# A change to a kernel

A Trainium2 kernel in raw Bass. Each change is traced through the code before it is run; then its result is given, and at the end why.

## The inputs

From the reference program:

~~~python
D_MODEL = 1024
BATCH = 1
SEQ = 512
DEPTH = 2
GRID_W = 64
CTX_LEN = 256
N_MIXERS = 2
N_FNET_LAYERS = (DEPTH + 1) // 2
N_RWKV_LAYERS = DEPTH // 2
N_VRES_LAYERS = N_RWKV_LAYERS - 1
FNET_GROUPS = 4
FNET_GROUP_DIM = D_MODEL // FNET_GROUPS
HEAD_SIZE = 64
N_HEADS = D_MODEL // HEAD_SIZE
D_DECAY_LORA = 64
D_AAA_LORA = 64
D_MV_LORA = 32
D_GATE_LORA = 128
N_DIRS = 2
N_EXPERTS = 16
D_EXPERT = 1024
CAPACITY_FACTOR = 2
NORM_EPS = 1e-6
LNX_EPS = 64e-5
CHUNK = 128
D_MIX = D_MODEL
GMLP_HEADS = 4
GMLP_HEAD_DIM = 64
GMLP_W = GMLP_HEADS * GMLP_HEAD_DIM
SSD_HEADS = 6
SSD_HEAD_DIM = 64
SSD_W = SSD_HEADS * SSD_HEAD_DIM
SSD_GROUPS = 2
SSD_STATE = 64
SSD_CONV = 4
SSD_XBC = SSD_W + 2 * SSD_GROUPS * SSD_STATE
MLA_HEADS = 6
MLA_NOPE = 64
MLA_ROPE = 32
MLA_V = 64
MLA_W = MLA_HEADS * MLA_V
MLA_Q_RANK = 384
MLA_KV_RANK = 256
ROPE_BASE = 10000.0
D_FF = 4 * D_MODEL
EPS = 1e-6
IN_WIDTHS = (2 * GMLP_W, SSD_W, SSD_XBC, SSD_HEADS, MLA_Q_RANK, MLA_KV_RANK, MLA_ROPE)
def setup_inputs(seed=0):
    out = dict(first_inputs(seed))
    for name, value in second_inputs(seed + 1).items():
        if name != "x":
            out[name + "_2"] = value
    return out
def setup_inputs(seed=0):
    import zlib
    import numpy as np
    out = dict(_drawn_inputs(seed))
    spreads = {}
    factors = {'ada_b': 3.055,
     'fnet_bo': 8.0,
     'rw_w1': 3.51,
     'rw_w2': 3.481,
     'rw_lnx_b': 8.0,
     'gmlp_v_norm_g_2': 8.0,
     'gmlp_b_s_2': 8.0,
     'ssd_conv_b_2': 2.832,
     'ssd_norm_g_2': 4.084,
     'mla_q_norm_g_2': 8.0,
     'mla_kv_norm_g_2': 8.0,
     'final_norm_g_2': 2.816}
    for name, (base, spread) in spreads.items():
        noise = np.random.default_rng([zlib.crc32(name.encode()), seed]).standard_normal(out[name].shape)
        drawn = base * np.exp(spread * noise) if base else spread * noise
        out[name] = __import__('jax').numpy.asarray(drawn.astype(out[name].dtype))
    for name, factor in factors.items():
        out[name] = (out[name] * factor).astype(out[name].dtype)
    return out
~~~

## The kernel

This version passes the check below. Parts that the changes do not touch are left out, as marked.

~~~python
import math
from contextlib import ExitStack
import numpy as np
import concourse.bass as bass
from concourse import mybir
F32 = mybir.dt.float32
F32R = mybir.dt.float32r
ALU = mybir.AluOpType
ACT = mybir.ActivationFunctionType
AX = mybir.AxisListType.X
P = 128
D = 1024
KT = D // P
# ... lines 14 to 31 left out
    off, at = 0, {}
# ... lines 33 to 37 left out
        at[name] = off
# ... lines 39 to 105 left out
def build(nc, a, out, table):
    marks = {}
    ctx = ExitStack()
    with ctx:
# ... lines 110 to 131 left out
        SCRW = 22900
        scr, scr_r = both("scr", [P, SCRW])
        ps = ctx.enter_context(nc.psum_tensor("ps", [P, 8, 512], F32))
        dram = {s: nc.dram_tensor(f"st_{s}", (P, KT, TA), F32).ap() for s in STREAMS}
        values_dram = nc.dram_tensor("st_v", (TA, D), F32).ap()
        def S(off, *dims, of=scr):
            n = int(np.prod(dims))
            assert off + n <= SCRW, (off, dims)
            t = of[:, off:off + n]
            if len(dims) == 2:
                return t.rearrange("p (a b) -> p a b", b=dims[1])
            if len(dims) == 3:
                return t.rearrange("p (a b c) -> p a b c", b=dims[1], c=dims[2])
            if len(dims) == 4:
                return t.rearrange("p (a b c d) -> p a b c d", b=dims[1], c=dims[2], d=dims[3])
            return t
# ... lines 148 to 170 left out
        tensor_done, vector_done, scalar_done, pool_done = (sems[e] for e in "TVAG")
# ... lines 172 to 174 left out
        def did(e, ins, name=None, by=1):
            count[e] += by
            if name is not None:
                assert name not in marks, name
                marks[name] = (e, count[e])
        def at(step):
            e, v = table.get(step, ("T", 1)) if not table else table[step]
            return sems[e], v
        def later(eng, step):
            e, v = table.get(step, ("T", 1)) if not table else table[step]
            fresh = waited.get((eng.engine, e), 0) < v
            if fresh:
                waited[eng.engine, e] = v
            return fresh
# ... lines 189 to 202 left out
        def bank(pe, key):
            while nbank[0] % 8 in pinned:
                nbank[0] += 1
            b = nbank[0] % 8
            nbank[0] += 1
            if owner[b] is not None:
                if later(pe, "free." + owner[b]):
                    pe.wait_ge(*at("free." + owner[b]))
            owner[b] = key
            marks["bank." + key] = ("bank", b)
            return ps[:, b, :]
# ... lines 214 to 219 left out
        def weight(pe, name, of=ring):
# ... lines 221 to 224 left out
            return of[0:min(P, rows), s, 0:n * cols].rearrange("p (k c) -> p k c", c=cols)
# ... lines 226 to 288 left out
        V, A_, T_, G_ = "V", "A", "T", "G"
# ... lines 290 to 293 left out
        def residual_scalar(act, tag, segs, norm, tiles=range(KT)):
            w = sum(s[1] for s in segs)
            if norm in SQUARES:
                for m in tiles:
# ... lines 298 to 303 left out
                    if norm in HIGH:
                        if later(act, f"{norm}.u{m}"):
                            act.wait_ge(*at(f"{norm}.u{m}"))
                        did(A_, act.activation(HHI[:, m, :], H[:, m, 0:TX], ACT.Copy).then_inc(scalar_done, 1), f"{HIGH[norm]}hh{m}")
# ... lines 308 to 336 left out
        def root_scalar(act, tag, segs):
            rs = small_rs
            for s0, sn in segs:
                t = tile(act, f"{tag}.ss{s0}")
                did(A_, act.activation(rs[:, s0:s0 + sn], t[:, 0:sn], ACT.Sqrt if tag in ADA_OF else ACT.Abs_reciprocal_sqrt, bias=eps[:, 0:1], scale=1.0 / D).then_inc(scalar_done, 1), f"free.{tag}.ss{s0}")
# ... lines 342 to 365 left out
        def low_vector(dve, norm, m):
# ... lines 367 to 369 left out
            did(V, dve.tensor_tensor(H_r[:, m, 0:TX], H[:, m, 0:TX], HHI[:, m, :].bitcast(F32), ALU.subtract).then_inc(vector_done, 1), f"{t0}hl{m}")
# ... lines 371 to 376 left out
        def mean_vector(dve, norm, to, tmp=None):
            t = tile(dve, f"{norm}.ss0")
            if norm == "n20":
                did(V, dve.tensor_scalar(tmp, t, 1.0 / D, EPS, ALU.mult, ALU.add).then_inc(vector_done, 1), f"free.{norm}.ss0")
                t = tile(dve, f"{norm}.ss1")
                did(V, dve.tensor_scalar(to, t, 1.0 / D, None, ALU.mult).then_inc(vector_done, 1), f"free.{norm}.ss1")
                dve.wait_ge(*own(dve, V))
                did(V, dve.scalar_tensor_tensor(to, tmp, EPS, to, ALU.mult, ALU.add).then_inc(vector_done, 1))
            else:
                did(V, dve.tensor_scalar(to, t, 1.0 / D, EPS, ALU.mult, ALU.add).then_inc(vector_done, 1), f"free.{norm}.ss0")
# ... lines 387 to 443 left out
        def ada_copy(act, b):
# ... lines 445 to 448 left out
            did(A_, act.activation(AP_[:, b % 2, :], t[:, 0:256], ACT.Copy).then_inc(scalar_done, 1), f"adc.{b}")
# ... lines 450 to 525 left out
        def fnet_tensor(pe):
# ... lines 527 to 540 left out
            for s0, sn, tts in ((TX, TC, (4, 5)), (0, TX, (0, 1, 2, 3))):
                def table_of(n, cs):
                    return DFT_T[:, n, cs * TX:cs * TX + TX] if s0 == 0 else DFT_TC[:, n, cs * TC:cs * TC + TC]
                for tt in tts:
# ... lines 545 to 548 left out
                for n, tt in enumerate(tts):
                    ins = pe.matmul(b[:, 0:sn], ZH[:, tt, :], table_of(n, 0), start=n == 0, stop=n == len(tts) - 1)
                did(T_, ins.then_inc(tensor_done, 1), f"fh.{s0}")
                for g in range(4):
                    b = bank(pe, f"f2.{g}.{s0}")
                    for cs in range(2):
                        for n, tt in enumerate(tts):
                            ins = pe.matmul(b[:, 0:sn], Z[:, tt, g, cs * P:cs * P + P], table_of(n, cs),
                                            start=cs == 0 and n == 0, stop=cs == 1 and n == len(tts) - 1)
                    did(T_, ins.then_inc(tensor_done, 1), f"f2.{g}.{s0}")
                    ada_tensor(pe, ADA_F2[0] + (0 if s0 else 4) + g)
            linear_tensor(pe, "fo", "fwo", lambda k, s0, sn: H[:, k, s0:s0 + sn], SEGS, lambda k: f"fy.{k}",
                          between=lambda n: ada_tensor(pe, ADA_FO[0] + n))
        def fnet_scalar(act):
            if later(act, "fz"):
                act.wait_ge(*at("fz"))
            for tt in range(6):
                for gg in range(2):
                    if gg:
                        t = tile(act, f"f1.{tt}.{gg}").rearrange("p (g c) -> p g c", c=256)
                        for lo, hi in ((0, P), (P + 1, 2 * P)):
                            did(A_, act.activation(Z[:, tt, 2:4, lo:hi], t[:, :, lo:hi], ACT.Copy).then_inc(scalar_done, 1))
                        did(A_, act.activation(ZH[:, tt, 64:P].rearrange("p (g c) -> p g c", c=32)[:, :, 0:1], t[:, :, P:P + 1],
                                               ACT.Copy).then_inc(scalar_done, 1), f"free.f1.{tt}.{gg}")
                    if (2 * tt + gg) % 3 < 2:
                        ada_scalar(act, ADA_F1[0] + (2 * tt + gg) // 3 * 2 + (2 * tt + gg) % 3)
            for s0, sn in (SEGS[1], SEGS[0]):
                y = YH[1 if s0 else 0]
                t = tile(act, f"fh.{s0}")
                did(A_, act.activation(y, t[:, 0:sn], ACT.Copy).then_inc(scalar_done, 1), f"free.fh.{s0}")
                for g in range(4):
                    if g % 2:
                        t = tile(act, f"f2.{g}.{s0}")
                        did(A_, act.activation(H[:, 2 * g + 1, s0 + 1:s0 + sn], t[:, sn - 1:0:-1], ACT.Copy).then_inc(scalar_done, 1))
                        did(A_, act.activation(H[:, 2 * g + 1, s0:s0 + 1], t[:, 0:1], ACT.Copy).then_inc(scalar_done, 1))
                        did(A_, act.activation(H[:, 2 * g, s0:s0 + sn], t[:, 0:sn], ACT.Copy).then_inc(scalar_done, 1), f"free.f2.{g}.{s0}")
                        act.wait_ge(*own(act, A_))
                        did(A_, act.activation(H[0:1, 2 * g + 1, s0:s0 + sn], y[32 * g:32 * g + 1, :], ACT.Copy).then_inc(scalar_done, 1))
                        if s0 == 0:
                            marks[f"fy.{2 * g}"] = marks[f"fy.{2 * g + 1}"] = (A_, count[A_])
                    ada_scalar(act, ADA_F2[0] + (0 if s0 else 4) + g)
            for b in range(*ADA_FO):
                ada_scalar(act, b)
        def fnet_vector(dve):
            did(V, dve.memset(Z[:, :, :, P:P + 1].rearrange("p t g c -> p (t g) c"), 0.0).then_inc(vector_done, 1))
            did(V, dve.memset(ZH[:, :, :], 0.0).then_inc(vector_done, 1), "fz")
            dve.wait_ge(*own(dve, V))
            for tt in range(6):
                t = tile(dve, f"f1.{tt}.0").rearrange("p (g c) -> p g c", c=256)
                for lo, hi in ((0, P), (P + 1, 2 * P)):
                    did(V, dve.tensor_copy(Z[:, tt, 0:2, lo:hi], t[:, :, lo:hi]).then_inc(vector_done, 1))
                did(V, dve.tensor_copy(ZH[:, tt, 0:64].rearrange("p (g c) -> p g c", c=32)[:, :, 0:1], t[:, :, P:P + 1]).then_inc(vector_done, 1),
                    f"free.f1.{tt}.0")
            for s0, sn in (SEGS[1], SEGS[0]):
                for g in (0, 2):
                    t = tile(dve, f"f2.{g}.{s0}")
                    did(V, dve.tensor_copy(H[:, 2 * g + 1, s0 + 1:s0 + sn], t[:, sn - 1:0:-1]).then_inc(vector_done, 1))
                    did(V, dve.tensor_copy(H[:, 2 * g + 1, s0:s0 + 1], t[:, 0:1]).then_inc(vector_done, 1))
                    did(V, dve.tensor_copy(H[:, 2 * g, s0:s0 + sn], t[:, 0:sn]).then_inc(vector_done, 1), f"free.f2.{g}.{s0}")
                    if later(dve, f"free.fh.{s0}"):
                        dve.wait_ge(*at(f"free.fh.{s0}"))
                    dve.wait_ge(*own(dve, V))
                    did(V, dve.tensor_copy(H[0:1, 2 * g + 1, s0:s0 + sn], YH[1 if s0 else 0][32 * g:32 * g + 1, :]).then_inc(vector_done, 1))
                    if s0 == 0:
                        marks[f"fy.{2 * g}"] = marks[f"fy.{2 * g + 1}"] = (V, count[V])
            bo = vec[:, VEC["fnet_bo"]:VEC["fnet_bo"] + 8].unsqueeze(2).to_broadcast([P, KT, 2])
            gate_vector(dve, 0, 0)
            did(V, dve.tensor_tensor(fb, ada[:, 0, 16:24, :], bo, ALU.mult).then_inc(vector_done, 1))
            dve.wait_ge(*own(dve, V))
            for k in range(KT):
                for i, (s0, sn) in enumerate(SEGS):
                    did(V, dve.tensor_scalar(X[:, k, s0:s0 + sn], X[:, k, s0:s0 + sn], fb[:, k, i:i + 1], None, ALU.add).then_inc(vector_done, 1))
            dve.wait_ge(*own(dve, V))
            residual_vector(dve, "fo", SEGS, (0, 0))
        HT = S(0, 6, D)
        YSX = S(6144, 8, D)
        YSC = S(14336, 4, D)
# ... lines 626 to 631 stand in the diff
        POST = S(21600, 6, NE)
        HDX = S(21696, 512)
        HIX = S(22208, 4, P)
        MX = S(22720, 8)
        M8 = scr[0:NE, 22728:22736]
        RANK = scr[0:NE, 19200 + TA:19200 + 2 * TA]
        POSM = scr[32:32 + NE, 20736:20736 + TA]
        SMX = S(0, 8, TX)
        SMC = S(4096, 4, TC)
        AB = S(5120, 2, 512)
        sel = S(19200, 12, P)
        def XS(q):
            return H[:, :, :].rearrange("p k t -> p (k t)")[:, 3072 * q:3072 * q + 3072].rearrange(
                "p (k e c) -> p k e c", k=KT, c=96)
        def moe_segs(i):
            return SEGS if i == 0 else XSEG
        def experts_tensor(pe, i, gather, spread):
            def product(nm, e, stat_x, stat_c):
                bx = bank(pe, f"{nm}x{i}.{e}")
                bc = bank(pe, f"{nm}c{i}.{e}") if i == 0 else None
                for half in range(2):
                    ks = range(4 * half, 4 * half + 4)
                    for k in ks:
                        if nm != "d":
                            if later(pe, f"free.xs{i}.{e // 4}.{k}"):
                                pe.wait_ge(*at(f"free.xs{i}.{e // 4}.{k}"))
                        for n in range(2):
                            w = weight(pe, f"w{nm}{i}.{e}.{half}.{n}")
                            ins = pe.matmul(bx[64 * n:64 * n + 64, :], stat_x(k), w[:, k % 4, :], start=k == 0, stop=k == KT - 1)
                    for k in ks if i == 0 else ():
                        for n in range(4):
                            w = weight(pe, f"w{nm}{i}.{e}.{half}.{n // 2}")
                            o = 256 * (n % 2)
                            ins = pe.matmul(bc[32 * n:32 * n + 32, 0:256], stat_c(k), w[:, k % 4, o:o + 256],
                                            start=k == 0, stop=k == KT - 1)
                    if half == 0:
                        did(T_, ins.then_inc(tensor_done, 1))
                        for n in range(2):
                            marks[f"wf.w{nm}{i}.{e}.0.{n}"] = (T_, count[T_])
                did(T_, ins.then_inc(tensor_done, 1), f"{nm}x{i}.{e}")
                marks[f"{nm}c{i}.{e}"] = (T_, count[T_])
                for n in range(2):
                    marks[f"wf.w{nm}{i}.{e}.1.{n}"] = (T_, count[T_])
            def turn(e):
                if later(pe, f"hd{i}.{e}"):
                    pe.wait_ge(*at(f"hd{i}.{e}"))
                b = bank(pe, f"hx{i}.{e}")
                for f in range(4):
                    ins = pe.transpose(b[:, f * P:f * P + P], HDX[:, f * P:f * P + P], ident[:, :])
                did(T_, ins.then_inc(tensor_done, 1), f"hx{i}.{e}")
                if i == 0:
                    b = bank(pe, f"hc{i}.{e}")
                    for f in range(2):
                        ins = pe.transpose(b[:, f * P:f * P + P], HDC[:, f * P:f * P + P], ident[:, :])
                    did(T_, ins.then_inc(tensor_done, 1), f"hc{i}.{e}")
            def second(e):
                if later(pe, f"hi{i}.{e}"):
                    pe.wait_ge(*at(f"hi{i}.{e}"))
                product("d", e, lambda f: HIX[:, f % 4, 64 * (f // 4):64 * (f // 4) + 64],
                        lambda f: HIC[:, f % 2, 32 * (f // 2):32 * (f // 2) + 32])
            for e in range(NE):
                xs = XS((e // 4) % 2)
                def first(nm):
                    product(nm, e, lambda k: xs[:, k, e % 4, 0:64], lambda k: xs[:, k, e % 4, 64:96])
                if e:
                    turn(e - 1)
                first("g")
                if e:
                    second(e - 1)
                first("u")
                if e % 4 == 0 and e < 12:
                    gather(e // 4 + 1)
                if e >= 12:
                    spread(e - 12)
            turn(NE - 1)
            second(NE - 1)
        def experts_scalar(act, i, spread):
            def turned(e):
                t = tile(act, f"hx{i}.{e}")
                if e:
                    if later(act, f"dx{i}.{e - 1}"):
                        act.wait_ge(*at(f"dx{i}.{e - 1}"))
                did(A_, act.activation(HIX[:, :, :].rearrange("p f c -> p (f c)"), t, ACT.Copy).then_inc(scalar_done, 1), f"free.hx{i}.{e}")
                if i == 0:
                    t = tile(act, f"hc{i}.{e}")
                    did(A_, act.activation(HIC[:, :, :].rearrange("p f c -> p (f c)"), t[:, 0:256], ACT.Copy).then_inc(scalar_done, 1), f"free.hc{i}.{e}")
                marks[f"hi{i}.{e}"] = (A_, count[A_])
            def out(e):
                t = tile(act, f"dx{i}.{e}")
                for n in range(2):
                    o = 64 * (e % 2)
                    did(A_, act.activation(YSX[o:o + 64, e // 2, 512 * n:512 * n + 512], t[64 * n:64 * n + 64, :], ACT.Copy).then_inc(scalar_done, 1))
                marks[f"free.dx{i}.{e}"] = (A_, count[A_])
                if i == 0:
                    t = tile(act, f"dc{i}.{e}")
                    o = 32 * (e % 4)
                    for n in range(4):
# ... lines 729 to 734 stand in the diff
                t = tile(act, f"gx{i}.{e}")
                did(A_, act.activation(HDX, t, ACT.Silu).then_inc(scalar_done, 1), f"free.gx{i}.{e}")
                if i == 0:
                    t = tile(act, f"gc{i}.{e}")
                    did(A_, act.activation(HDC, t[:, 0:256], ACT.Silu).then_inc(scalar_done, 1), f"free.gc{i}.{e}")
                if e:
                    out(e - 1)
                if e >= 12:
                    spread(e - 12)
            turned(NE - 1)
            out(NE - 1)
            marks[f"ys{i}"] = (A_, count[A_])
        def experts_vector(dve, i, onehot, take, spread):
# ... lines 748 to 753 stand in the diff
                did(V, dve.tensor_tensor(HDX, t, HDX, ALU.mult).then_inc(vector_done, 1), f"free.ux{i}.{e}")
                if i == 0:
                    t = tile(dve, f"uc{i}.{e}")
                    if later(dve, f"free.gc{i}.{e}"):
                        dve.wait_ge(*at(f"free.gc{i}.{e}"))
                    did(V, dve.tensor_tensor(HDC, t[:, 0:256], HDC, ALU.mult).then_inc(vector_done, 1), f"free.uc{i}.{e}")
                marks[f"hd{i}.{e}"] = (V, count[V])
                if e % 4 == 0 and e < 12:
                    take(e // 4 + 1)
                if e >= 12:
                    spread(e - 12)
        def spread_items(i, part):
            n = 2 if i == 1 else 3
            for j in range(n * part, n * part + n):
                yield (j, "", j) if j < 8 else (j, "c", j - 8)
        def moe_tensor(pe, i):
            segs = moe_segs(i)
            ntt = 6 if i == 0 else 4
            w = weight(pe, f"router{i}")
            b = bank(pe, f"rt{i}")
            for tt in range(ntt):
                for k in range(KT):
                    if later(pe, f"m{i}.h{k}"):
                        pe.wait_ge(*at(f"m{i}.h{k}"))
                    ins = pe.matmul(b[:, tt * NE:tt * NE + NE], H[:, k, tt * P:tt * P + P], w[:, k, :],
                                    start=k == 0, stop=k == KT - 1)
            did(T_, ins.then_inc(tensor_done, 1), f"rt{i}")
            marks[f"wf.router{i}"] = (T_, count[T_])
            for tt in range(ntt):
                for half in range(2):
                    b = bank(pe, f"ht{i}.{tt}.{half}")
                    for k in range(4):
                        ins = pe.transpose(b[:, k * P:k * P + P], H[:, 4 * half + k, tt * P:tt * P + P], ident[:, :])
                    did(T_, ins.then_inc(tensor_done, 1), f"ht{i}.{tt}.{half}")
            if later(pe, f"aff{i}"):
                pe.wait_ge(*at(f"aff{i}"))
            for n, (s0, sn) in enumerate(segs):
                b = bank(pe, f"at{i}.{s0}")
                for tt in range(sn // P):
                    ins = pe.transpose(b[0:NE, tt * P:tt * P + P], AFF[:, s0 // P + tt, :], ident[:, :])
                did(T_, ins.then_inc(tensor_done, 1), f"at{i}.{s0}")
            if i == 0:
                for b in range(*ADA_TOPK):
                    ada_tensor(pe, b, b == ADA_TOPK[1] - 1)
            if later(pe, f"posm{i}"):
                pe.wait_ge(*at(f"posm{i}"))
            b = bank(pe, f"pt{i}")
            for tt in range(ntt):
                ins = pe.transpose(b[:, tt * NE:tt * NE + NE], POSM[:, tt * P:tt * P + P],
                                   ident[32:32 + NE, 32:32 + NE])
            did(T_, ins.then_inc(tensor_done, 1), f"pt{i}")
            def gather(q):
                if later(pe, f"gm{i}.{q}"):
                    pe.wait_ge(*at(f"gm{i}.{q}"))
# ... lines 808 to 813 stand in the diff
                        ins = pe.matmul(b[:, 0:256], HT[:, tt, k * P:k * P + P], GM[:, tt, :], start=tt == 0, stop=tt == 3)
                    if i == 0:
                        for tt in (4, 5):
                            ins = pe.matmul(b[:, 256:384], HT[:, tt, k * P:k * P + P], GM[:, tt, 0:128],
                                            start=tt == 4, stop=tt == 5)
                    did(T_, ins.then_inc(tensor_done, 1), f"xs{i}.{q}.{k}")
            gather(0)
            def spread(part):
                if later(pe, f"sel{i}"):
                    pe.wait_ge(*at(f"sel{i}"))
                for n, pre, j in spread_items(i, part):
                    w, s0 = (TX, 0) if pre == "" else (TC, TX)
                    for nm, src, r in (("pb", POSM, 32), ("ab", AT, 0)):
                        b = bank(pe, f"{nm}{i}.{pre}{j}")
                        did(T_, pe.matmul(b[:, 0:w], sel[r:r + NE, n, :], src[:, s0:s0 + w], start=True, stop=True).then_inc(tensor_done, 1), f"{nm}{i}.{pre}{j}")
            experts_tensor(pe, i, gather, spread)
            if later(pe, f"ys{i}"):
                pe.wait_ge(*at(f"ys{i}"))
            for m in range(KT):
                for s0, sn in segs:
                    b = bank(pe, f"mo{i}.{m}.{s0}")
                    ys, sm, nj, pre = (YSX, SMX, 8, "") if s0 == 0 else (YSC, SMC, 4, "c")
                    for j in range(nj):
                        if later(pe, f"free.pb{i}.{pre}{j}"):
                            pe.wait_ge(*at(f"free.pb{i}.{pre}{j}"))
                        ins = pe.matmul(b[:, 0:sn], ys[:, j, m * P:m * P + P], sm[:, j, :], start=j == 0, stop=j == nj - 1)
                    did(T_, ins.then_inc(tensor_done, 1), f"mo{i}.{m}.{s0}")
        def moe_scalar(act, i):
            ntt = 6 if i == 0 else 4
            if later(act, f"lg{i}"):
                act.wait_ge(*at(f"lg{i}"))
            did(A_, act.activation(AFF[:, 0:ntt, :], AFF[:, 0:ntt, :], ACT.Exp).then_inc(scalar_done, 1), f"ex{i}")
            for tt in range(ntt):
                for half in range(2):
                    t = tile(act, f"ht{i}.{tt}.{half}")
                    did(A_, act.activation(HT[:, tt, 512 * half:512 * half + 512], t, ACT.Copy).then_inc(scalar_done, 1), f"free.ht{i}.{tt}.{half}")
            for s0, sn in moe_segs(i):
                t = tile(act, f"at{i}.{s0}")
                did(A_, act.activation(AT[:, s0:s0 + sn], t[0:NE, 0:sn], ACT.Copy).then_inc(scalar_done, 1), f"free.at{i}.{s0}")
            if i == 0:
                for b in range(*ADA_TOPK):
                    ada_scalar(act, b, b == ADA_TOPK[1] - 1)
            def spread(part):
                for n, pre, j in spread_items(i, part):
                    w = TX if pre == "" else TC
                    t = tile(act, f"ab{i}.{pre}{j}")
                    if n >= 2:
                        if later(act, f"free.pb{i}.{'' if n - 2 < 8 else 'c'}{n - 2 if n - 2 < 8 else n - 10}"):
                            act.wait_ge(*at(f"free.pb{i}.{'' if n - 2 < 8 else 'c'}{n - 2 if n - 2 < 8 else n - 10}"))
                    did(A_, act.activation(AB[:, n % 2, 0:w], t[:, 0:w], ACT.Copy).then_inc(scalar_done, 1), f"free.ab{i}.{pre}{j}")
            experts_scalar(act, i, spread)
            residual_scalar(act, f"mo{i}", moe_segs(i), NEXT[f"moe{i}"])
        def moe_vector(dve, i):
            segs = moe_segs(i)
            ntt = 6 if i == 0 else 4
            w = TA if i == 0 else TX
            t = tile(dve, f"rt{i}")[:, 0:ntt * NE].rearrange("p (t e) -> p t e", e=NE)
            did(V, dve.tensor_reduce(MX[:, 0:ntt], t, AX, ALU.max).then_inc(vector_done, 1))
            dve.wait_ge(*own(dve, V))
            did(V, dve.tensor_tensor(AFF[:, 0:ntt, :], t, MX[:, 0:ntt].unsqueeze(2).to_broadcast([P, ntt, NE]),
                                     ALU.subtract).then_inc(vector_done, 1), f"lg{i}")
            marks[f"free.rt{i}"] = marks[f"lg{i}"]
            if later(dve, f"ex{i}"):
                dve.wait_ge(*at(f"ex{i}"))
            did(V, dve.tensor_reduce(MX[:, 0:ntt], AFF[:, 0:ntt, :], AX, ALU.add).then_inc(vector_done, 1))
            dve.wait_ge(*own(dve, V))
            did(V, dve.reciprocal(MX[:, 0:ntt], MX[:, 0:ntt]).then_inc(vector_done, 1))
            dve.wait_ge(*own(dve, V))
            did(V, dve.tensor_tensor(AFF[:, 0:ntt, :], AFF[:, 0:ntt, :],
                                     MX[:, 0:ntt].unsqueeze(2).to_broadcast([P, ntt, NE]), ALU.mult).then_inc(vector_done, 1), f"aff{i}")
            for s0, sn in segs:
                if later(dve, f"free.at{i}.{s0}"):
                    dve.wait_ge(*at(f"free.at{i}.{s0}"))
                did(V, dve.tensor_copy(WORK[:, s0:s0 + sn], AT[:, s0:s0 + sn]).then_inc(vector_done, 1))
                dve.wait_ge(*own(dve, V))
                for r in range(2 * sn // NE // 8):
                    did(V, dve.max(M8, WORK[:, s0:s0 + sn]).then_inc(vector_done, 1))
                    dve.wait_ge(*own(dve, V))
                    did(V, dve.match_replace(WORK[:, s0:s0 + sn], M8, WORK[:, s0:s0 + sn], -1.0).then_inc(vector_done, 1))
                    dve.wait_ge(*own(dve, V))
            did(V, dve.tensor_scalar(WORK[:, 0:w], WORK[:, 0:w], 0.0, None, ALU.is_lt).then_inc(vector_done, 1))
            dve.wait_ge(*own(dve, V))
            for s0, sn in segs:
                did(V, dve.tensor_tensor_scan(RANK[:, s0:s0 + sn], ones[0:NE, 0:1].to_broadcast([NE, sn]),
                                              WORK[:, s0:s0 + sn], 0.0, ALU.mult, ALU.add).then_inc(vector_done, 1))
            dve.wait_ge(*own(dve, V))
            did(V, dve.tensor_tensor(RANK[:, 0:w], RANK[:, 0:w], WORK[:, 0:w], ALU.mult).then_inc(vector_done, 1))
            dve.wait_ge(*own(dve, V))
            did(V, dve.tensor_scalar(POSM[:, 0:w], RANK[:, 0:w], -1.0, None, ALU.add).then_inc(vector_done, 1), f"posm{i}")
            t = tile(dve, f"pt{i}")
            did(V, dve.tensor_copy(POST[:, 0:ntt, :], t[:, 0:ntt * NE].rearrange("p (t e) -> p t e", e=NE)).then_inc(vector_done, 1), f"free.pt{i}")
            dve.wait_ge(*own(dve, V))
            def onehot(q):
                if q:
                    if later(dve, f"xs{i}.{q - 1}.{KT - 1}"):
                        dve.wait_ge(*at(f"xs{i}.{q - 1}.{KT - 1}"))
# ... lines 910 to 916 stand in the diff
            def take(q):
                xs = XS(q % 2)
                if q >= 2:
                    if later(dve, f"ux{i}.{4 * (q - 2) + 3}"):
                        dve.wait_ge(*at(f"ux{i}.{4 * (q - 2) + 3}"))
                else:
                    if later(dve, f"ht{i}.{ntt - 1}.1"):
                        dve.wait_ge(*at(f"ht{i}.{ntt - 1}.1"))
                for k in range(KT):
                    t = tile(dve, f"xs{i}.{q}.{k}")
                    did(V, dve.tensor_copy(xs[:, k, :, 0:64], t[:, 0:256].rearrange("p (e c) -> p e c", c=64)).then_inc(vector_done, 1), None if i == 0 else f"free.xs{i}.{q}.{k}")
                    if i == 0:
                        did(V, dve.tensor_copy(xs[:, k, :, 64:96], t[:, 256:384].rearrange("p (e c) -> p e c", c=32)).then_inc(vector_done, 1), f"free.xs{i}.{q}.{k}")
            onehot(0)
            take(0)
            def spread(part):
                for n, pre, j in spread_items(i, part):
                    sn, sm = (TX, SMX) if pre == "" else (TC, SMC)
                    t = tile(dve, f"pb{i}.{pre}{j}")
                    if later(dve, f"free.ab{i}.{pre}{j}"):
                        dve.wait_ge(*at(f"free.ab{i}.{pre}{j}"))
                    did(V, dve.scalar_tensor_tensor(sm[:, j, :], t[:, 0:sn], col("iop", 0 if pre == "" else 1),
                                                    AB[:, n % 2, 0:sn], ALU.is_equal, ALU.mult).then_inc(vector_done, 1), f"free.pb{i}.{pre}{j}")
            experts_vector(dve, i, onehot, take, spread)
            residual_vector(dve, f"mo{i}", segs, (i, 1), NEXT[f"moe{i}"])
        def moe_pool(pool, i):
            if later(pool, f"xs{i}.3.{KT - 1}"):
                pool.wait_ge(*at(f"xs{i}.3.{KT - 1}"))
            for r in (0, 32):
                did("aux", pool.dma_start(sel[r:r + NE, :, :], a["sel"].rearrange("e (j p) -> e j p", p=P)).then_inc(constants_in, 16), f"sel{i}" if r else None, by=16)
        XX = S(0, KT, TA)
        XJ = S(6144, KT, TA)
        ST = [S(12288 + TA * n, TA) for n in range(10)]
        LH = S(12288 + 10 * TA, 2, TA)
        SQ, RN, AS0, AS1 = ST[5], ST[6], ST[8], ST[9]
        KS = [ST[7], S(12288 + 12 * TA, TA)]
        HALF = float(math.exp(-0.5))
        order = (1, 4, 2, 3, 0, 5)
        EXP_AFTER = 2
        def jsegs(j):
            return XSEG if j in (0, 5) else SEGS
        def rw_tensor(pe):
            def xj(j):
                return lambda k, s0, sn: XJ[:, k, s0:s0 + sn]
            def down(tag, wn, j, last_name, of=XJ):
                w = weight(pe, wn)
                for s0, sn in jsegs(j):
                    b = bank(pe, f"{tag}.{s0}")
                    for k in range(KT):
                        if later(pe, f"xj{j}.{k}"):
                            pe.wait_ge(*at(f"xj{j}.{k}"))
                        ins = pe.matmul(b[:, 0:sn], w[:, k, :], of[:, k, s0:s0 + sn], start=k == 0, stop=k == KT - 1)
                    did(T_, ins.then_inc(tensor_done, 1), f"{tag}.{s0}")
                marks["wf." + wn] = (T_, count[T_])
                marks[f"xjfree{j}"] = (T_, count[T_])
            down("lw", "w1", 1, None)
            w = weight(pe, "w2")
            for d in range(2):
                for m in range(KT):
                    for s0, sn in SEGS:
                        if later(pe, "free.lw.0"):
                            pe.wait_ge(*at("free.lw.0"))
                        if later(pe, "free.lw.512"):
                            pe.wait_ge(*at("free.lw.512"))
                        b = bank(pe, f"zw{d}.{m}.{s0}")
                        did(T_, pe.matmul(b[:, 0:sn], w[64 * d:64 * d + 64, 0, m * P:m * P + P],
                                          LH[64 * d:64 * d + 64, 0, s0:s0 + sn], start=True, stop=True).then_inc(tensor_done, 1), f"zw{d}.{m}.{s0}")
# ... lines 984 to 1043 left out
        def rw_vector(dve):
            def sub(k, o0, n, i0):
                did(V, dve.tensor_tensor(XX[:, k, o0:o0 + n], H[:, k, i0:i0 + n], H[:, k, o0:o0 + n], ALU.subtract).then_inc(vector_done, 1))
            def neg(out_, in_):
                did(V, dve.tensor_scalar(out_, in_, -1.0, None, ALU.mult).then_inc(vector_done, 1))
            for k in range(KT):
# ... lines 1050 to 1053 left out
                if k < 2:
                    did(V, dve.tensor_tensor(xx[:, :, 1:64], hx[:, :, 0:63], hx[:, :, 1:64], ALU.subtract).then_inc(vector_done, 1))
                    neg(xx[:, :, 0:1], hx[:, :, 0:1])
                elif k < 4:
                    did(V, dve.tensor_tensor(xx[:, :, 0:63], hx[:, :, 1:64], hx[:, :, 0:63], ALU.subtract).then_inc(vector_done, 1))
# ... lines 1059 to 1144 left out
        def rw_scalar(act):
# ... lines 1146 to 1173 left out
            lora("la", 1, ACT.Copy, SEGS)
            for m in range(KT):
# ... lines 1176 to 1178 left out
                for s0, sn in SEGS:
                    t = tile(act, f"k.{m}.{s0}")
                    did(A_, act.activation(KS[m % 2][:, s0:s0 + sn], t[:, 0:sn], ACT.Copy).then_inc(scalar_done, 1), f"free.k.{m}.{s0}")
# ... lines 1182 to 1212 left out
            for tag in ("v", "r", "g"):
# ... lines 1214 to 1217 left out
                for m in range(KT):
# ... lines 1219 to 1222 left out
                    for tt in range(3 * (m % 2), 3 * (m % 2) + 3) if tag == "v" else ():
                        t = tile(act, f"v.{m // 2}.{tt}")
                        did(A_, act.activation(ST[s][:, 256 * (tt % 3):256 * (tt % 3) + 256], t[:, 0:256], ACT.Copy).then_inc(scalar_done, 1), f"free.v.{m // 2}.{tt}")
                    if tag != "v":
                        t = tile(act, f"{tag}.{m}.0")
                        did(A_, act.activation(ST[s][:, 0:TX], t, ACT.Copy).then_inc(scalar_done, 1), f"free.{tag}.{m}.0")
# ... lines 1229 to 1319 left out
        def rows(q):
            return slice(64 * q, 64 * q + 64)
# ... lines 1322 to 1325 left out
        def chunk_streams(d, img):
            lo, hi, every = slice(0, 64), slice(64, 128), slice(0, 128)
            return [(4, f"lw{d}", every), (0, f"kd{d}", lo), (3, f"kd{d}", hi), (3, f"kka{d}", lo), (0, f"kka{d}", hi),
# ... lines 1329 to 1352 left out
        def chunk_evict(act, u, d, c, img, first):
            sc = SC[u // 2 % 2][d]
            for b4 in range(4):
# ... lines 1356 to 1362 left out
                did(A_, act.activation(odd(sc[rows(1 - q), 8 * g:8 * g + 8, :], 1)[:, :, 0:CH],
                                       t[rows(1 - q), :, 0:CH], ACT.Copy).then_inc(scalar_done, 1))
                did(A_, act.activation(odd(sc[rows(q), 8 * g:8 * g + 8, :], 0)[:, :, 0:CH],
                                       t[rows(q), :, 0:CH], ACT.Copy).then_inc(scalar_done, 1), f"nb{u}.{b4}")
# ... lines 1367 to 1428 left out
        def wkv_scalar(act):
            def factor(un, l):
                u, d, c, img, first = un
                for g in range(2):
                    t = tile(act, f"G{u}.{l}.{g}")
                    did(A_, act.activation(GT[d][:, 4 * g:4 * g + 4, :], pairs(t), ACT.Copy).then_inc(scalar_done, 1), f"free.G{u}.{l}.{g}")
            def solution(u, d, c, img, first):
                sv = SV[u // 2 % 2][d]
                for g in range(2):
                    t = pairs(tile(act, f"S{u}.{g}"))
                    for q in range(2):
                        did(A_, act.activation(sv[q][rows(1 - q), 4 * g:4 * g + 4, :], t[rows(1 - q)], ACT.Copy).then_inc(scalar_done, 1))
                    marks[f"free.S{u}.{g}"] = (A_, count[A_])
            steps = list(units())
            for n in range(NCH + 1):
# ... lines 1444 to 1446 left out
                for u, d, c, img, first in before:
                    for g in range(2):
                        t = tile(act, f"Q{u}.{g}")
                        did(A_, act.activation(QB[d][:, 4 * g:4 * g + 4, :], pairs(t), ACT.Copy).then_inc(scalar_done, 1), f"free.Q{u}.{g}")
# ... lines 1451 to 1458 left out
                for u, d, c, img, first in now:
                    for q in range(2):
                        t = tile(act, f"T{u}.{q}")
                        did(A_, act.activation(odd(BKT[d], q), t.rearrange("p (h c) -> p h c", c=CH), ACT.Copy).then_inc(scalar_done, 1), f"free.T{u}.{q}")
# ... lines 1463 to 1548 left out
        def wkv_tensor(pe):
            def each(g):
                return [(j, q, slice((j % 4) * CH, (j % 4) * CH + CH)) for j in range(4 * g, 4 * g + 4) for q in range(2)]
# ... lines 1552 to 1739 left out
        def post_scalar(act):
            def operands(m):
# ... lines 1742 to 1750 left out
                did(A_, act.activation(POB[m % 2], t, ACT.Copy).then_inc(scalar_done, 1), f"free.bo.{m}")
# ... lines 1752 to 1829 left out
        HR = slice(64, 96)
        HS_ = slice(96, 128)
# ... lines 1832 to 1937 left out
        def mla_scalar(act, l):
# ... lines 1939 to 1946 left out
            for nm, n, o in (("cq", 3, CQ), ("ckv", 2, CKV)):
                for m in range(n):
# ... lines 1949 to 1951 left out
                    did(A_, act.activation(o[:, m, :], t, ACT.Copy).then_inc(scalar_done, 1), f"{t0}c{nm}{m}")
# ... lines 1953 to 1961 left out
            for h in range(6):
                t = tile(act, f"{t0}q{h}")
                did(A_, act.activation(QT[0:64, h, :], t[0:64, :], ACT.Copy).then_inc(scalar_done, 1), f"{t0}qn{h}")
            for j in range(3):
                t = tile(act, f"{t0}k{j}")
                for q in range(2):
                    did(A_, act.activation(KTT[0:64, 2 * j + q, :], t[rows(q), :], ACT.Copy).then_inc(scalar_done, 1))
                marks[f"free.{t0}k{j}"] = marks[f"{t0}kt{2 * j}"] = marks[f"{t0}kt{2 * j + 1}"] = (A_, count[A_])
            for tt in range(4):
                t = tile(act, f"{t0}vt{tt}")
                did(A_, act.activation(VT[:, tt, :], t[:, 0:384], ACT.Copy).then_inc(scalar_done, 1), f"free.{t0}vt{tt}")
# ... lines 1973 to 1983 left out
            def turned(n):
# ... lines 1985 to 1990 left out
                did(A_, act.activation(PTT[:, n % 2, 0:w], t[:, 0:w], ACT.Copy).then_inc(scalar_done, 1), f"free.{t0}pt{n}")
# ... lines 1992 to 2235 left out
        def mix_scalar(act, l):
# ... lines 2237 to 2259 left out
            for h in range(6):
                t = tile(act, f"{t0}ab{h}")
                did(A_, act.activation(ABS[:, h, :], t, ACT.Copy).then_inc(scalar_done, 1), f"free.{t0}ab{h}")
            for c in range(4):
                t = tile(act, f"{t0}tok{c}")
                did(A_, act.activation(TOK[:, c, :], t, ACT.Copy).then_inc(scalar_done, 1), f"free.{t0}tok{c}")
# ... lines 2266 to 2286 left out
        def mix_vector(dve, l):
# ... lines 2288 to 2337 left out
            did(V, dve.tensor_tensor(DEC[:, 0, :].rearrange("p (c h) -> p c h", h=6), ends, a2, ALU.subtract).then_inc(vector_done, 1))
            did(V, dve.tensor_copy(DEC[:, 1, :].rearrange("p (c h) -> p c h", h=6), ends).then_inc(vector_done, 1), f"{t0}dc")
            for h in range(6):
                for c in range(4):
                    did(V, dve.tensor_scalar(WW[:, h, c * P:c * P + P], ABS[:, h, c * P:c * P + P],
                                             AC2[:, 0, 6 * c + h:6 * c + h + 1], 0.0, ALU.subtract, ALU.min).then_inc(vector_done, 1))
# ... lines 2344 to 2421 left out
            for m, rr, g in ((0, slice(0, P), 0), (1, rows(0), 0), (1, rows(1), 1), (2, slice(0, P), 1)):
# ... lines 2423 to 2426 left out
        HBL = S(0, 8, TX, of=scr_r)
        WHI = [S(4096 + 2048 * n, 2048, of=scr_r) for n in range(2)]
        HHI = S(8192, KT, TX, of=scr_r)
        HBH = S(12288, 16, TX, of=scr_r)
# ... lines 2431 to 2446 left out
        def high_weights(act, l, j):
# ... lines 2448 to 2454 left out
            did(A_, act.activation(WHI[j % 2], ring[:, place[name][0], :], ACT.Copy).then_inc(scalar_done, 1), f"wh.{name}")
        def low_weights(dve, l, j):
# ... lines 2457 to 2460 left out
            did(V, dve.tensor_tensor(ring_r[:, at_slot, :], ring[:, at_slot, :], WHI[j % 2].bitcast(F32), ALU.subtract).then_inc(vector_done, 1), f"ws.{name}")
        def mlp_tensor(pe, l):
            t0 = f"i{l}."
            for j, (half, kind, i, n, name) in enumerate(mlp_slots(l)):
# ... lines 2465 to 2468 left out
                if kind == 1:
                    for m in range(2):
                        f = 16 * half + 2 * i + m
                        b = bank(pe, f"{t0}m1.{f}")
                        for k in range(KT):
                            if later(pe, f"{t0}hl{k}"):
                                pe.wait_ge(*at(f"{t0}hl{k}"))
                            o = slice(m * P, m * P + P)
# ... lines 2477 to 2483 left out
                else:
                    if i == 0:
                        banks = [bank(pe, f"{t0}m2{half}.{4 * n + m}.0") for m in range(4)]
                    for m in range(4):
                        o = slice(m * P, m * P + P)
# ... lines 2489 to 2502 left out
        def mlp_scalar(act, l):
# ... lines 2504 to 2507 left out
            for j, (half, kind, i, n, name) in enumerate(slots):
                if kind == 1:
# ... lines 2510 to 2515 left out
                    for f in (16 * half + 2 * i, 16 * half + 2 * i + 1):
# ... lines 2517 to 2521 left out
                        did(A_, act.activation(HBH[:, f % 16, :], RL[:, f % 2, :], ACT.Copy).then_inc(scalar_done, 1), f"{t0}hbh{f}")
# ... lines 2523 to 2526 left out
        def mlp_vector(dve, l):
# ... lines 2528 to 2532 left out
            for j, (half, kind, i, n, name) in enumerate(slots):
                if kind == 1:
# ... lines 2535 to 2538 left out
                    for f in (16 * half + 2 * i, 16 * half + 2 * i + 1):
                        if later(dve, f"{t0}hbh{f}"):
                            dve.wait_ge(*at(f"{t0}hbh{f}"))
                        did(V, dve.tensor_tensor(low_tile(f % 16), halves(RL[:, f % 2, :]),
                                                 halves(HBH[:, f % 16, :].bitcast(F32)), ALU.subtract).then_inc(vector_done, 1), f"{t0}hb{f}")
# ... lines 2544 to 2765 left out
def constants():
# ... lines 2767 to 2787 left out
    for d in range(2):
        strict, incl = (s < t, s <= t) if d == 0 else (s > t, s >= t)
        md.append(np.tile(np.concatenate([strict, incl], 1), (2, 1)))
        for l in range(LEVELS):
            lo, hi = (s >> l, t >> l) if d == 0 else (t >> l, s >> l)
            lm.append(np.tile((lo % 2 == 0) & (hi == lo + 1), (2, 1)))
# ... lines 2794 to 2808 left out
def layout(x):
    c = constants()
    n = {k: np.asarray(v) for k, v in x.items()}
    parts = {
        "norm_g": feature_cols(n["norm_g"].reshape(4, D)), "fnet_bo": feature_cols(n["fnet_bo"]),
        "mix": feature_cols(n["rw_mix"][0]), "w0": feature_cols(n["rw_w0"][0]), "a0": feature_cols(n["rw_a0"][0]),
        "kk": feature_cols(n["rw_kk"]), "ka": feature_cols(n["rw_ka"]), "rk": feature_cols(n["rw_rk"].reshape(1, D)),
# ... lines 2816 to 2830 left out
    krcat = np.zeros((2, D, P), np.float32)
    krcat[:, :, 0:6], krcat[:, :, 64:96] = w_in[:, :, 1536:1542], kr
    krcat[:, :, 96:112], krcat[:, :, 112:128] = kr[:, :, 16:], kr[:, :, :16]
    arrays = {
        "vecs": vecs, "xT": n["x"][0].T, "ctxT": n["ctx"][0].T,
        "w1cat": n["rw_w1"][0].transpose(1, 0, 2).reshape(D, P), "a1cat": n["rw_a1"][0].transpose(1, 0, 2).reshape(D, P),
        "w2cat": n["rw_w2"][0].reshape(P, D), "a2cat": n["rw_a2"][0].reshape(P, D),
# ... lines 2838 to 2850 left out
def kernel(**inputs):
# ... lines 2852 to 2855 left out
    for _ in range(2):
# ... lines 2857 to 2859 left out
        out = nc.dram_tensor("outT", (D, TX), F32, kind="ExternalOutput").ap()
# ... lines 2861 to 2863 left out
~~~

## The check

Each version is built for the chip and then run in the instruction-level simulator with its race detector on. The run must end, and the outputs must be finite and agree with the reference within bounds. A version can fail by a data race, a semaphore race, a deadlock, NaN or inf, wrong values, a read of memory that it has not written, or a refusal by the build. The simulator fills memory that was never written with NaN and refuses most reads of bytes that still belong to an earlier tile.

## Change 1, to the kernel above

~~~diff
--- before.py
+++ after.py
@@ -626,6 +626,9 @@
         HDC = S(18432, 256)
         HIC = S(18688, 2, P)
         GM = S(19200, 6, 256)
+        GM_r = S(19200, 6, 256, of=scr_r)
+        HTL = S(0, 6, D, of=scr_r)
+        HTH = [S(10240 + D * tt if tt < 4 else 16384 + D * (tt - 4), D, of=scr_r) for tt in range(6)]
         WORK = scr[0:NE, 19200:19200 + TA]
         AT = scr[0:NE, 20736:20736 + TA]
         AFF = S(21504, 6, NE)
@@ -729,6 +732,10 @@
                         did(A_, act.activation(YSC[o:o + 32, e // 4, 256 * n:256 * n + 256], t[32 * n:32 * n + 32, 0:256],
                                                ACT.Copy).then_inc(scalar_done, 1))
                     marks[f"free.dc{i}.{e}"] = (A_, count[A_])
+            for tt in range(6) if i == 0 else ():
+                if later(act, f"xs{i}.0.{KT - 1}"):
+                    act.wait_ge(*at(f"xs{i}.0.{KT - 1}"))
+                did(A_, act.activation(HTH[tt], HT[:, tt, :], ACT.Copy).then_inc(scalar_done, 1), f"hth{tt}")
             for e in range(NE):
                 if e:
                     turned(e - 1)
@@ -748,6 +755,10 @@
             for e in range(NE):
                 if e % 4 == 0 and e < 12:
                     onehot(e // 4 + 1)
+                for tt in range(6) if i == 0 and e == 0 else ():
+                    if later(dve, f"hth{tt}"):
+                        dve.wait_ge(*at(f"hth{tt}"))
+                    did(V, dve.tensor_tensor(HTL[:, tt, :], HT[:, tt, :], HTH[tt].bitcast(F32), ALU.subtract).then_inc(vector_done, 1), "htl" if tt == 5 else None)
                 t = tile(dve, f"ux{i}.{e}")
                 if later(dve, f"free.gx{i}.{e}"):
                     dve.wait_ge(*at(f"free.gx{i}.{e}"))
@@ -808,6 +819,18 @@
                 for step in [f"free.ht{i}.{tt}.{hf}" for tt in range(ntt) for hf in range(2)]:
                     if later(pe, step):
                         pe.wait_ge(*at(step))
+                if i == 0 and q:
+                    if later(pe, "htl"):
+                        pe.wait_ge(*at("htl"))
+                    for k in range(KT):
+                        b = bank(pe, f"xs{i}.{q}.{k}")
+                        for lo, w, tts in ((0, 256, range(4)), (256, 128, (4, 5))):
+                            for tt in tts:
+                                o = slice(k * P, k * P + P)
+                                pe.matmul(b[:, lo:lo + w], HTL[:, tt, o], GM_r[:, tt, 0:w], start=tt == tts[0], stop=False)
+                                ins = pe.matmul(b[:, lo:lo + w], HTH[tt][:, o], GM_r[:, tt, 0:w], start=False, stop=tt == tts[-1])
+                        did(T_, ins.then_inc(tensor_done, 1), f"xs{i}.{q}.{k}")
+                    return
                 for k in range(KT):
                     b = bank(pe, f"xs{i}.{q}.{k}")
                     for tt in range(4):
@@ -910,7 +933,7 @@
                 for tt in range(ntt):
                     c = CAPX if tt < 4 else CAPC
                     did(V, dve.tensor_tensor(
-                        GM[:, tt, 0:4 * c].rearrange("p (e c) -> p e c", c=c),
+                        (GM_r if i == 0 else GM)[:, tt, 0:4 * c].rearrange("p (e c) -> p e c", c=c),
                         iota[:, 0:c].unsqueeze(1).to_broadcast([P, 4, c]),
                         POST[:, tt, 4 * q:4 * q + 4].unsqueeze(2).to_broadcast([P, 4, c]), ALU.is_equal).then_inc(vector_done, 1))
                 marks[f"gm{i}.{q}"] = (V, count[V])
~~~

### Trace

1. The hunks, in order.
- Hunk 1: new views on `scr_r`: `GM_r` (words 19200–20736), `HTL` (0–6144, the bytes of `HT`), `HTH[tt]` (1024 words each).
- Hunk 2: ScalarE, `i == 0`, before the expert loop: waits `xs0.0.7`, copies `HT[:, tt, :]` to `HTH[tt]`, marks `hth{tt}`.
- Hunk 3: VectorE, `e == 0`: waits `hth{tt}`, writes `HTL = HT - HTH` in place, marks `htl` at tt = 5.
- Hunk 4: TensorE `gather(q)` for `i == 0`, q = 1..3: waits `htl`, two float32r matmuls per tt into bank `xs0.q.k`.
- Hunk 5: `onehot` writes `GM_r` instead of `GM` when `i == 0`.

2. Where `HTH` lies. tt = 0..3 gives 10240, 11264, 12288, 13312, ending at 14336. tt = 4, 5 gives 16384 and 17408, ending at 18432. `YSX = S(6144, 8, D)` spans 6144–14336, slot j at 6144 + 1024j, so `HTH[0..3]` are `YSX` slots 4..7. `YSC = S(14336, 4, D)` has slots at 14336, 15360, 16384, 17408, so `HTH[4]`, `HTH[5]` are `YSC` slots 2, 3. `HDC` starts at 18432, just clear. All ends are below `SCRW = 22900`.

3. Does `out(e)` overwrite `HTH` while a gather still reads it? `out(e)` writes `YSX[o:o + 64, e // 2, ...]` and `YSC[o:o + 32, e // 4, ...]`. Slot 4 of `YSX` and slot 2 of `YSC` are both first written at e = 8. For e = 0..7 the slots are `YSX` 0..3 and `YSC` 0..1, outside `HTH`. The last reader is `gather(e // 4 + 1)` at e = 8, which is `gather(3)`. TensorE order: trip e = 8 is `turn(7)`, `first("g")`, `second(7)`, `first("u")`, `gather(3)`; trip e = 9 is `turn(8)`, `first("g")`, `second(8)`. `out(8)` begins with `tile(act, "dx0.8")`, and `dx0.8` is marked in `second(8)`, after `gather(3)`. The Trainium skill, "TensorE: Matmul & The Clock Gate", states that matmuls start and end in program order, so the increment on the last matmul covers the earlier ones. The body of `tile` is left out; the printed code uses it as the wait on the named product. The margin is one trip, and it holds. The ScalarE writes to `HTH` come before `out(8)` through the chain `hth5`, `htl`, `gather(3)`, `dx0.8`.

4. Does an earlier phase still use 10240–14336 or 16384–18432 when `HTH` is written? The copies wait on `xs0.0.7`, a TensorE mark later than every FNet matmul and `rt0`. On ScalarE they follow `ada_scalar(act, b, ...)` of `ADA_TOPK`. The addresses of `AP_`, `Z`, `ZH`, `YH` and the other ada buffers are in lines left out. `ADA_TOPK` is the last ada range among the printed lines, and its matmuls precede `gather(0)`. Nothing printed places a live buffer there.

5. ScalarE reads `HT`, which ScalarE wrote (`free.ht0.{tt}.{half}`). Is the same-engine read ordered? `gather(0)` waits on every `free.ht{i}.{tt}.{hf}` before its matmuls, and the new copy waits on `xs0.0.7`, so all twelve writes are complete. `later` emits that wait at tt = 0 only, which is enough for tt = 1..5.

6. The in-place write `HTL` over `HT`. Readers of `HT`: `gather(0)`, done at `xs0.0.7`; `onehot(1)` waits on `xs{i}.{q - 1}.{KT - 1}` = `xs0.0.7` directly ahead of the new loop on VectorE. The ScalarE read of `HT[:, tt, :]` is done at `hth{tt}`, waited per tt. The six subtractions touch disjoint ranges. TensorE waits on `htl`, a count on `vector_done` that includes all six increments. After that, `HT` holds only the low part; gathers 1..3 take the new branch and `return`, so no plain read of `HT` remains for `i == 0`. For `i == 1`, `moe_scalar` rewrites `HT` and the old path runs.

7. `SMX = S(0, 8, TX)`, `SMC`, `AB` overlay `HTL` and are written in `spread` from e = 12. The VectorE write follows `tile(dve, "pb0.0")`, the ScalarE write `tile(act, "ab0.0")`, both TensorE marks after `gather(3)`. Closed by those two waits.

8. Can the new waits form a cycle? ScalarE needs `xs0.0.7`: `gather(0)` needs `gm0.0` (VectorE `onehot(0)`), `free.ht*` (earlier on ScalarE), and banks. Its eight banks were last owned by ada and `pt0` tiles, whose releases stand before the new copies on ScalarE or before `take(0)` on VectorE; if it wraps onto its own bank, `take(0)` frees it. VectorE then waits `hth*` before `tile(dve, "ux0.0")`; ScalarE reaches `hth5` with no further wait. TensorE meanwhile runs `first("g")`, `first("u")` for e = 0 on four banks freed by `take(0)`, then waits `gm0.1`, `htl`. Both are produced before `ux0.0` is consumed. In `gather(1)` the eight banks need `free.gx0.0`, `free.gc0.0` (ScalarE, after the copies) and `free.ux0.0`, `free.uc0.0` (VectorE, after `htl`). Each is reachable; no cycle.

9. PSUM accumulation in one bank. First group: columns 0:256, tt = 0..3, `start` on the first matmul only, eight matmuls, `stop` on the last. Second: columns 256:384, `start` at tt = 4. The Trainium skill, "PSUM — Partial Sum Buffer", states that a starting matmul clears the written-bits of the bank but leaves the data. The first group is finished by then and nothing adds to it later, so its sums survive. The first matmul of each pair carries no increment and no `did`, so the counts stay in step.

10. Values. `GM_r` holds `is_equal` results, 0 or 1, exact in any format. tt < 4 writes 4·`CAPX` columns, tt ≥ 4 writes 4·`CAPC`; `take` uses c = 64 and 32, giving 256 and 128, which match the widths read. The result is (`HTL` + `HTH`)ᵀ·`GM`, and `HTL` is `HT - HTH`, so the sum returns `HT` up to the rounding of the low part.

11. Legality. Both operands of each new matmul are float32r SBUF views, 128 partitions, output 128 partitions by 256 or 128 columns, within 512. Their intended writers write through `scr_r`: an activation Copy and a `tensor_tensor`, the forms printed in `high_weights` and `low_weights`. The subtraction's two SBUF inputs both start at partition 0. Open points: `gather(0)` now reads as float32 `GM` what was written as `GM_r`, and the bytes under `HTL`, `HTH`, `GM_r` also have plain float32 writers (`HT`, `YSX`, `WORK`, `RANK`). The Trainium skill does not say whether the build checks all writers of a float32r operand; `both` is left out. For each float32r read the most recent writer is a float32r one, by steps 3, 6 and 10.

12. Weighing. No certain fault was found. The riskiest new access is `out(8)` writing `YSX` slot 4 and `YSC` slot 2 over `HTH`; it is closed by `t = tile(act, f"dx{i}.{e}")`, whose mark follows `gather(3)` on TensorE. Remaining risks, in order: a build refusal over mixed float32 and float32r writers, then an overlap with an unprinted ada buffer. The forecast is a pass.

Verdict before the run: it passes the check (chance of passing: 77 in 100).

### Result

The version read memory that it had not written, or went out of bounds.

~~~text
RuntimeError: Attempt to read data for sbuf tensor scr (id: 22) accessed memory that's potentially conflicting with
  - scr_rounded (line 117, 
~~~

## Trying a fix

Step 11 names it: `gather(0)` reads plain `GM` (`scr`, id 22) after `onehot(0)` wrote `GM_r` (`scr_rounded`, likely declared at line 117; the message is cut there). Only `gather(0)` reads the q = 0 mask, so its writer must use `scr`; other printed reads match their writers.

~~~diff
--- before.py
+++ after.py
@@ -934,5 +934,5 @@
                     c = CAPX if tt < 4 else CAPC
                     did(V, dve.tensor_tensor(
-                        (GM_r if i == 0 else GM)[:, tt, 0:4 * c].rearrange("p (e c) -> p e c", c=c),
+                        (GM_r if i == 0 and q else GM)[:, tt, 0:4 * c].rearrange("p (e c) -> p e c", c=c),
                         iota[:, 0:c].unsqueeze(1).to_broadcast([P, 4, c]),
                         POST[:, tt, 4 * q:4 * q + 4].unsqueeze(2).to_broadcast([P, 4, c]), ALU.is_equal).then_inc(vector_done, 1))
~~~

With q = 0 the mask is written and read through `scr`; for q = 1 to 3 `GM_r` is written anew after `xs0.{q - 1}.7` and read through `scr_r`. `HTL` and `HTH` likewise match their readers. No count, wait or address changes. What remains is an unprinted buffer under `HTH`, or a build rule on mixed writers of float32r operands; the run got past the build, so the second weighs little. Chance of passing: 85 in 100.

The patched version passed the check.

The pass confirms the name mismatch; the patched version was not run on a chip. Values, addresses and waits stay the same, so the patch quiets the check by following its naming rule. It gives up nothing: gathers 1 to 3 keep float32r. "its writer must use `scr`" is too strong: the reader could use the writer's name, as in `HHI[:, m, :].bitcast(F32)`. Line 117 as a declaration was a guess at left-out lines.

## Why change 1 failed

The message and the repair together support the deciding rule: the simulator treats the two names as separate tensors and refuses most reads through one of bytes that the other wrote last, this matmul's read of `GM` among them. Before the change, `onehot` and `gather` both used `GM`. Only the checker objects: both views start at 19200, `gm{i}.{q}` orders write before read, and the values are 0 or 1.

The trace in hindsight. Step 11 reached the line and left it as an open point. It then asked only whether the build checks the writers of a float32r operand, and closed with "For each float32r read the most recent writer is a float32r one". That covers reads through `scr_r`; the opposite direction, a read through `scr` after a write through `scr_r`, was left unexamined.

The printed code showed the pattern: `HHI[:, m, :].bitcast(F32)`, `WHI[j % 2].bitcast(F32)` and the change's own `HTH[tt].bitcast(F32)` all read rounded data under the writer's name. The `GM` read at q = 0 broke it.

Step 12 ranked a build refusal first and forecast a pass; the version built and failed in the simulator, on a read that its list of risks did not name. Step 3's order holds: `out(8)` over `HTH` stands unchanged in the patched version and is no fault there, so step 12 was wrong to call it the riskiest new access; that was the q = 0 read of `GM`.

To carry over. When a writer is moved to an aliasing view such as `GM_r` of `scr_r`, list every remaining reader of those bytes, including fall-through paths such as q = 0, and check that each reads under the name of the last writer.
